# A change to a kernel

A Trainium2 kernel in raw Bass. Each change is traced through the code before it is run; then its result is given, and at the end why.

## The inputs

From the reference program:

~~~python
D_MODEL = 2048
BATCH = 1
SEQ = 256
DEPTH = 1
CHUNK = 64
EPS = 1e-6
ATTN_HEADS = 16
ATTN_KV_HEADS = 2
ATTN_HEAD_DIM = 64
ATTN_GROUP = ATTN_HEADS // ATTN_KV_HEADS
ATTN_WIDTH = ATTN_HEADS * ATTN_HEAD_DIM
ATTN_KV_WIDTH = ATTN_KV_HEADS * ATTN_HEAD_DIM
WINDOW = 128
WINDOW_CHUNKS = WINDOW // CHUNK
HG_WIDTH = D_MODEL - ATTN_WIDTH
HG_EXPAND = 128
HG_HEADS = HG_WIDTH // HG_EXPAND
HG_KEY_DIM = HG_EXPAND
HG_VAL_DIM = HG_WIDTH // HG_HEADS
HG_KEY_WIDTH = HG_HEADS * HG_KEY_DIM
D_MIX = ATTN_WIDTH + HG_WIDTH
D_FF = 5632
CONV_WIDTH = 3
SPLIT_SIZES = (ATTN_WIDTH, ATTN_KV_WIDTH, ATTN_KV_WIDTH, HG_KEY_WIDTH, HG_KEY_WIDTH, HG_WIDTH, HG_WIDTH)
SPLIT_POINTS = tuple(int(s) for s in np.cumsum(SPLIT_SIZES)[:-1])
D_IN_PROJ = int(sum(SPLIT_SIZES))
kernel_name = "hybrid_swa_hgrn2_convffn"
_drawn_inputs = setup_inputs
def setup_inputs(seed: int = 0) -> dict:
    key = jax.random.key(seed)
    ks = jax.random.split(key, 16)
    nrm = jax.random.normal
    return {
        "x": nrm(ks[0], (BATCH, SEQ, D_MODEL), jnp.float32),
        "attn_norm": 1.0 + 0.02 * nrm(ks[1], (DEPTH, D_MODEL), jnp.float32),
        "w_in": nrm(ks[2], (DEPTH, D_MODEL, D_IN_PROJ), jnp.float32) * D_MODEL ** -0.5,
        "q_norm": 1.0 + 0.02 * nrm(ks[3], (DEPTH, ATTN_HEAD_DIM), jnp.float32),
        "k_norm": 1.0 + 0.02 * nrm(ks[4], (DEPTH, ATTN_HEAD_DIM), jnp.float32),
        "attn_sinks": 0.5 * nrm(ks[5], (DEPTH, ATTN_HEADS), jnp.float32),
        "hg_lb_logits": 0.5 * nrm(ks[6], (DEPTH + 1, HG_KEY_WIDTH), jnp.float32),
        "hg_norm": 1.0 + 0.02 * nrm(ks[7], (DEPTH, HG_VAL_DIM), jnp.float32),
        "w_out": nrm(ks[8], (DEPTH, D_MIX, D_MODEL), jnp.float32) * D_MIX ** -0.5,
        "ffn_norm": 1.0 + 0.02 * nrm(ks[9], (DEPTH, D_MODEL), jnp.float32),
        "w_ffn_up": nrm(ks[10], (DEPTH, D_MODEL, 2 * D_FF), jnp.float32) * D_MODEL ** -0.5,
        "ffn_conv_w": nrm(ks[11], (DEPTH, CONV_WIDTH, 2 * D_FF), jnp.float32) * CONV_WIDTH ** -0.5,
        "ffn_conv_b": 0.01 * nrm(ks[12], (DEPTH, 2 * D_FF), jnp.float32),
        "w_ffn_down": nrm(ks[13], (DEPTH, D_FF, D_MODEL), jnp.float32) * D_FF ** -0.5,
    }
def setup_inputs(seed=0):
    import zlib
    import numpy as np
    out = dict(_drawn_inputs(seed))
    spreads = {}
    factors = {'attn_norm': 3.967,
     'q_norm': 8.0,
     'k_norm': 8.0,
     'attn_sinks': 8.0,
     'hg_norm': 6.236,
     'ffn_norm': 11.593,
     'ffn_conv_b': 24.499}
    for name, (base, spread) in spreads.items():
        noise = np.random.default_rng([zlib.crc32(name.encode()), seed]).standard_normal(out[name].shape)
        drawn = base * np.exp(spread * noise) if base else spread * noise
        out[name] = __import__('jax').numpy.asarray(drawn.astype(out[name].dtype))
    for name, factor in factors.items():
        out[name] = (out[name] * factor).astype(out[name].dtype)
    return out
~~~

## The kernel

This version passes the check below. Parts that the changes do not touch are left out, as marked.

~~~python
import concourse.bass as bass
from concourse import mybir
from contextlib import ExitStack
F32 = mybir.dt.float32
F32R = mybir.dt.float32r
I32 = mybir.dt.int32
ACT = mybir.ActivationFunctionType
ALU = mybir.AluOpType
AX = mybir.AxisListType.X
P = 128
D_MODEL, SEQ, CHUNK = 2048, 256, 64
EPS = 1e-6
HEADS, KV_HEADS, HEAD_DIM = 16, 2, 64
HG_HEADS, HG_DIM = 8, 128
D_FF, CONV = 5632, 3
KT = D_MODEL // P
KT_FF = D_FF // P
TT = SEQ // P
RING = 4
HALF_UNIT = 512
FREE = 1
BANK_PAIRS = 2
GC = 256
GT = 512
# ... lines 25 to 37 left out
UP_GROUPS = D_FF // GC
OUT_GROUPS = D_MODEL // GT
COLUMN_TILES = [slice(0, HALF), slice(HALF, P)]
NARROW_TILES = [slice(k, k + NARROW) for k in range(0, P, NARROW)]
CHUNKS = KT // 4
Q_F0 = 1 + Q_GROUPS
QUADS_OUT = KT // 8
# ... lines 45 to 51 stand in the diff
KEYS = 2 * P
PENALTIES = 12
FAR = -1e34
ROW = P * 4
EXP_MAX = 2.0 ** 62
FORGET_MIN = 2.0 ** -63
def hybrid_layer(nc, x, attn_norm, w_in, q_norm, k_norm, sinks, lb_logits, hg_norm, w_out,
                 ffn_norm, w_up, conv_w, conv_b, w_down, out):
    ctx = ExitStack()
    with ctx:
        def sb(name, shape, dt=F32):
            return ctx.enter_context(nc.sbuf_tensor(name, shape, dt))
        def sem(name):
            return ctx.enter_context(nc.semaphore(name))
        def align_next(name):
            start = nc.sbuf_base + -nc.sbuf_base % 32
            if start % ROW:
                sb(name, [P, (-start % ROW) // 4])
# ... lines 70 to 75 stand in the diff
        ident = sb("ident", [P, P])
        head_mean = sb("head_mean", [P, P])
        all_mean = sb("all_mean", [P, P])
        neg_sink = sb("neg_sink", [P, HEADS])
        sink = sb("sink", [P, HEADS])
        eps = sb("eps", [P, 1])
        rows = sb("rows", [P, 1 + 1 + CONV, P])
        N_SMALL = 2 * HG_HEADS + 3 + 2 * KT
# ... lines 84 to 104 left out
        def region(name, size):
            align_next("ahead_of_" + name)
            sb(name, [P, size // 4])
            return [nc.sbuf_base - size, nc.sbuf_base]
        def sb_at(place, name, shape, dt=F32):
            size = 4
            for n in shape[1:]:
                size *= n
            start = place[0]
            place[0] += size
            place[0] += -place[0] % ROW
            assert place[0] <= place[1], name
            return nc.alloc_sbuf_tensor_at(name, shape, dt, offset=start)
        small = region("small_region", 8448)
        place = list(small)
# ... lines 120 to 123 left out
        place = list(small)
        U = sb_at(place, "U", [P, 2, SEQ + 2])
        C = sb_at(place, "C", [P, 2, 2, SEQ])
        large = region("large_region", KT_FF * 2 * SEQ * 4)
        place = list(large)
# ... lines 129 to 149 left out
        penalty = sb_at(ahead_of_e, "penalty", [P, PENALTIES, KEYS])
        place = list(setup_place)
        apart = sb_at(place, "apart", [P, KEYS])
        place = [large[0] + KT // 2 * 2 * SEQ * 4, large[0] + KT * 2 * SEQ * 4]
        kz = sb_at(place, "kz", [P, KV_HEADS * 2, SEQ])
        vt = sb_at(place, "vt", [P, 3, P])
        QN = sb_at(place, "QN", [P, 2, SEQ])
        PR = sb_at(place, "PR", [P, 4, KEYS])
        top = sb_at(place, "top", [P, 4, TT])
        place = list(setup_place)
        PT = sb_at(place, "PT", [P, 2, 2, 2, 2, P])
        exp_sink = sb("exp_sink", [P, 2, TT, 4])
        den = sb("den", [P, 2, TT, 4])
        place = list(shared)
# ... lines 164 to 169 stand in the diff
        units_split = sem("units_split")
        units_used = sem("units_used")
        groups_evacuated = sem("groups_evacuated")
        x_loaded = [sem(f"x_loaded{t}") for t in range(TT)]
        second_gains_loaded = sem("second_gains_loaded")
        gains_loaded, small_loaded, conv_loaded = sem("gains_loaded"), sem("small_loaded"), sem("conv_loaded")
        ident_made, banks_cleared, mean_cleared, all_mean_made = (
            sem("ident_made"), sem("banks_cleared"), sem("mean_cleared"), sem("all_mean_made"))
        pool_done, masks_made, cols_made, params_made = (
            sem("pool_done"), sem("masks_made"), sem("cols_made"), sem("params_made"))
        setup_step, mask_step, dist_made = sem("setup_step"), sem("mask_step"), sem("dist_made")
        param_step, param_exp = sem("param_step"), sem("param_exp")
        rows_transposed, xk_cleared = sem("rows_transposed"), sem("xk_cleared")
        w_in_taken = sem("w_in_taken")
        half_hi, half_split = sem("half_hi"), sem("half_split")
        penalties_made, q_eps_from = sem("penalties_made"), sem("q_eps_from")
        x_squared, x_summed, x_rms, x_rs, row_spread, row_made = (
            sem("x_squared"), sem("x_summed"), sem("x_rms"), sem("x_rs"),
            sem("row_spread"), sem("row_made"))
        x_transposed, h_hi, h_lo, u_summed = (
            sem("x_transposed"), sem("h_hi"), sem("h_lo"), sem("u_summed"))
        att_squared, att_mean, att_ln, att_rs, k_normed = (
            sem("att_squared"), sem("att_mean"), sem("att_ln"), sem("att_rs"), sem("k_normed"))
        kz_made, v_transposed, vt_made = (
            sem("kz_made"), sem("v_transposed"), sem("vt_made"))
        scores_made, biased, max_made, top_made = (
            sem("scores_made"), sem("biased"), sem("max_made"), sem("top_made"))
        exp_made, p_transposed, pt_made, pv_made = (
            sem("exp_made"), sem("p_transposed"), sem("pt_made"), sem("pv_made"))
        sink_made, den_summed, den_inverted, p_scaled = (
            sem("sink_made"), sem("den_summed"), sem("den_inverted"), sem("p_scaled"))
        att_hi, att_lo = sem("att_hi"), sem("att_lo")
        sg_clamped, sg_exp, sg_ln, sg_made = (
            sem("sg_clamped"), sem("sg_exp"), sem("sg_ln"), sem("sg_made"))
        forget_scaled, forget_made, log_made, k_made, sum_made = (
            sem("forget_scaled"), sem("forget_made"), sem("log_made"), sem("k_made"), sem("sum_made"))
        exponents_made, decays_made, silu_q, q_scaled, silu_g = (
            sem("exponents_made"), sem("decays_made"), sem("silu_q"), sem("q_scaled"), sem("silu_g"))
        centre_made = sem("centre_made")
        halves_copied, halves_added = sem("halves_copied"), sem("halves_added")
        v_made, levels_made, st_written, st_turn, st_made, negated = (
            sem("v_made"), sem("levels_made"), sem("st_written"), sem("st_turn"), sem("st_made"),
            sem("negated"))
        o_made, o_squared, o_ln, o_rs = sem("o_made"), sem("o_squared"), sem("o_ln"), sem("o_rs")
        o_gated, o_turned, hg_hi, hg_lo = sem("o_gated"), sem("o_turned"), sem("hg_hi"), sem("hg_lo")
# ... lines 215 to 222 stand in the diff
        w_out_v = w_out.rearrange("(k p) n -> p k n", p=P)
        w_up_v = w_up.rearrange("(k p) n -> p k n", p=P)
        w_down_v = w_down.rearrange("(k p) n -> p k n", p=P)
        x_v = x.rearrange("(t p) n -> p t n", p=P)
        out_v = out.rearrange("(t p) n -> p t n", p=P)
        def pair_of(group):
            b = 2 * ((group + 1) % BANK_PAIRS)
            return bank[b], bank[b + 1]
        bank_x = [bank[4], bank[5], bank[6], bank[7], bank[1], bank[2], bank[3], bank[4]]
        X_BANKS = 7
        bank_rows = bank[5]
        bank_s, bank_p = bank[2:4], bank[4:6]
        low_banks, high_banks = [bank[0], bank[6]], [bank[1], bank[7]]
# ... lines 236 to 243 left out
        bank_scores = [bank[2:4], bank[4:6]]
        bank_o = bank[4]
        IG_QUADS = [Q_F0 + 4 * j + c for j in range(PAIRS) for c in (2, 3)]
        OF_I, OF_G = slice(0, GC), slice(GC, 2 * GC)
        CROSS, WITHIN = slice(P, 2 * P), 2 * P
        def loads_until(quad):
            if isinstance(quad, int):
                return quad + 1 + sum(q <= quad for q in IG_QUADS)
# ... lines 252 to 257 stand in the diff
        block = ctx.enter_context(nc.Block())
        @block.sync
        def _(sp):
            def load_unit(quad, i, view, row, rows_n, col, cols_n):
                sp.wait_ge(units_split, quad * RING + i + 1)
                sp.dma_start(raw[:, i, :].rearrange("p (k n) -> p k n", k=rows_n),
                             view[:, row:row + rows_n, bass.ds(col, cols_n)]).then_inc(loaded[i], 16)
            def load_channels(quad, view, col):
                for i in range(RING):
                    load_unit(quad, i, view, 4 * i, 4, col, GC)
            for t in range(TT):
                sp.dma_start(xt[:, t, :], x_v[:, t, :]).then_inc(x_loaded[t], 16)
# ... lines 270 to 272 left out
            for i in range(2):
                c = slice(i * HEAD_DIM, (i + 1) * HEAD_DIM)
                sp.dma_start(rows[Q_GAIN:Q_GAIN + 1, 0, c], q_norm).then_inc(small_loaded, 16)
                sp.dma_start(rows[K_GAIN:K_GAIN + 1, 0, c], k_norm).then_inc(small_loaded, 16)
            sp.dma_start(rows[HG_GAIN:HG_GAIN + 1, 0, :], hg_norm).then_inc(small_loaded, 16)
# ... lines 278 to 283 left out
            sp.dma_start(sink[:, :], sinks.broadcast_to([P, HEADS])).then_inc(conv_loaded, 16)
            with sp.Fori(0, Q_GROUPS) as g:
                load_channels(g + 1, w_in_v, g * GC + COL_Q)
            def load_i_and_g(quad, j):
                for u in range(2 * RING):
                    q, i = quad + u // RING, u % RING
                    sp.wait_ge(units_split, q * RING + i + 1)
                    for k in range(2):
                        sp.dma_start(raw[:, i, k * GT:(k + 1) * GT].rearrange("p (a n) -> p a n", a=2),
                                     w_ig_v[:, 2 * u + k, :, bass.ds(j * GC, GC)]).then_inc(loaded[i], 16)
            load_channels(Q_F0, w_in_v, COL_HF)
            load_channels(Q_F0 + 1, w_in_v, COL_HQ)
            with sp.Fori(0, PAIRS - 1) as j:
                load_i_and_g(j * 4 + Q_F0 + 2, j)
                load_channels(j * 4 + Q_F0 + 4, w_in_v, j * GC + COL_HF + GC)
                load_channels(j * 4 + Q_F0 + 5, w_in_v, j * GC + COL_HQ + GC)
            load_i_and_g(Q_OUT - 2, PAIRS - 1)
            with sp.Fori(0, OUT_GROUPS) as n:
                for c in range(QUADS_OUT):
                    for i in range(RING):
                        load_unit(n * QUADS_OUT + Q_OUT + c, i, w_out_v, 8 * c + 2 * i, 2, n * GT, GT)
# ... lines 305 to 315 stand in the diff
            pool.sem_inc(units_used, RING)
            pool.sem_inc(groups_evacuated, BANK_PAIRS)
            for s in (st_made, ab_made):
                pool.sem_inc(s, FREE)
            pool.memset(ident[:, :], 0.0).then_inc(setup_step, 1)
            pool.wait_ge(setup_step, 1)
            pool.affine_select(out=ident[:, :], in_=ident[:, :], compare_op=ALU.not_equal, fill=1.0,
# ... lines 323 to 359 left out
        def _(act):
# ... lines 361 to 365 left out
            def make_hi(quad, i):
                act.wait_ge(loaded[i], loads_until(quad) * 16)
                act.wait_ge(units_used, quad * RING + i + 1)
                act.copy(w_hi[:, i, :], raw[:, i, :]).then_inc(units_hi, 1)
# ... lines 370 to 394 left out
            act.wait_ge(loaded[0], loads_until(0) * 16)
            act.copy(w_hi[:, 0, 0:HALF_UNIT], raw[:, 0, 0:HALF_UNIT]).then_inc(half_hi, 1)
            act.copy(w_hi[:, 0, HALF_UNIT:], raw[:, 0, HALF_UNIT:]).then_inc(units_hi, 1)
# ... lines 398 to 418 left out
            def spread_row(n):
                act.wait_ge(row_spread, n + 1)
                act.copy(x_rms_row[:, :], bank[6][:, 0:SEQ]).then_inc(row_made, 1)
# ... lines 422 to 441 left out
            act.copy(vt[:, :, :].rearrange("p t c -> p (t c)"), bank_p[0][:, 0:3 * P]).then_inc(vt_made, 1)
            make_hi(2, 1)
            make_hi(2, 2)
            def copy_halves(quad, n, banks):
                act.wait_ge(units_used, (quad + 2) * RING)
# ... lines 447 to 452 left out
                for b in range(2):
                    act.copy(RS[:, b * SEQ:(b + 1) * SEQ], banks[b][:, SEQ:2 * SEQ]).then_inc(halves_copied, 1)
# ... lines 455 to 498 left out
            def sigmoid_exp(taken, src):
                act.wait_ge(w_in_taken, taken)
                act.activation(SG[:, :], src, ACT.Exp, scale=-1.0).then_inc(sg_exp, 1)
# ... lines 502 to 511 left out
            def q_slot(j, quad, attention_ends=False):
# ... lines 513 to 518 left out
                for h in range(2):
                    act.activation(FE[:, h, :], SG[:, h * SEQ:(h + 1) * SEQ], ACT.Identity,
                                   scale=one_lb[:, bass.ds(j * 2 + h, 1)],
                                   bias=lb[:, bass.ds(j * 2 + h, 1)]).then_inc(forget_scaled, 1)
# ... lines 523 to 555 left out
            def f_slot_of_next(j, quad, last=False):
                act.wait_ge(units_used, (quad + 1) * RING)
# ... lines 558 to 593 left out
            def second_norm(n):
                act.wait_ge(groups_evacuated, G_OUT + n + 1 + BANK_PAIRS)
# ... lines 596 to 620 left out
            def last_tap(n, ab, g):
                act.wait_ge(groups_evacuated, n + BANK_PAIRS + G_UP + 1)
                for c in range(2):
                    col = g * 2 + ab * (N_CONV // 2) + c
                    act.activation(C[:, ab, c, :], U[:, c, 2:SEQ + 2], ACT.Identity,
                                   scale=cols[:, bass.ds(col + conv_col(2), 1)],
                                   bias=cols[:, bass.ds(col + C_BIAS, 1)]).then_inc(tap2, 1)
# ... lines 628 to 637 left out
            def b_work(g, quad):
# ... lines 639 to 641 left out
                make_hi(quad, 2)
                act.wait_ge(ab_made, g + 1 + FREE)
                act.copy(gated[:, bass.ds(g * 2, 2), 0:SEQ], C[:, 1, :, :]).then_inc(gated_hi, 1)
                make_hi(quad, 3)
            with act.Fori(0, UP_GROUPS - 1) as g:
                a_work(g, g * 2 + Q_UP + 2)
# ... lines 648 to 668 stand in the diff
                dve.wait_ge(units_hi, quad * RING + i + 1)
                dve.tensor_tensor(w_lo[:, i, :], raw[:, i, :], w_hi[:, i, :].bitcast(F32), ALU.subtract)\
                    .then_inc(units_split, 1)
            def evacuate(group, n, units, dst):
                dve.wait_ge(units_used, units + RING)
                b0, b1 = pair_of(group)
                dve.tensor_reduce(dst[:, 0, :], b0[:, :].rearrange("p (h t) -> p t h", h=2), AX, ALU.add)
                dve.tensor_reduce(dst[:, 1, :], b1[:, :].rearrange("p (h t) -> p t h", h=2), AX, ALU.add)\
                    .then_inc(u_summed, 1)
                dve.wait_ge(u_summed, n + 1)
                dve.tensor_tensor(dst, dst, x_rms_row[:, :].rearrange("p (c t) -> p c t", c=1)
                                  .broadcast_to([P, 2, SEQ]), ALU.mult).then_inc(groups_evacuated, 1)
# ... lines 681 to 700 left out
            def take(quad, src, dst):
                dve.wait_ge(units_used, (quad + 2) * RING)
# ... lines 703 to 705 left out
            def take_halves(n, banks, dst):
                add_halves(n, banks, dst).then_inc(halves_added, 1)
# ... lines 708 to 726 left out
            dve.tensor_copy(cols[:, 0:KT], bank[0][:, 0:KT]).then_inc(cols_made, 1)
# ... lines 728 to 730 left out
            dve.tensor_tensor(w_lo[:, 0, 0:HALF_UNIT], raw[:, 0, 0:HALF_UNIT], w_hi[:, 0, 0:HALF_UNIT].bitcast(F32),
                              ALU.subtract).then_inc(half_split, 1)
            dve.wait_ge(units_hi, 1)
            dve.tensor_tensor(w_lo[:, 0, HALF_UNIT:], raw[:, 0, HALF_UNIT:], w_hi[:, 0, HALF_UNIT:].bitcast(F32),
                              ALU.subtract).then_inc(units_split, 1)
# ... lines 736 to 742 left out
            first, second = slice(0, CHUNK), slice(CHUNK, P)
            later = apart[first, P:KEYS]
            dve.tensor_scalar(later, far[first], float(CHUNK), None, ALU.add).then_inc(dist_made, 1)
# ... lines 746 to 750 left out
            dve.memset(dist[first, CHUNK:P], FAR).then_inc(dist_made, 1)
# ... lines 752 to 758 left out
            dve.tensor_reduce(ss[:, :], ss_part[:, :, 0:2], AX, ALU.add).then_inc(q_eps_from, 1)
            dve.wait_ge(q_eps_from, 1)
            dve.tensor_scalar(q_eps[:, :], ss[:, :], EPS / D_MODEL, EPS * EPS, ALU.mult, ALU.add).then_inc(x_summed, 1)
# ... lines 762 to 769 left out
            dve.tensor_tensor(lb_t[:, 2, :], l1, lb_t[:, 0, :], ALU.subtract).then_inc(param_step, 1)
            dve.wait_ge(param_exp, 1)
            dve.tensor_tensor(lb_t[:, 3, :], lb_t[:, 1, :], lb_t[:, 2, :], ALU.add).then_inc(param_step, 1)
# ... lines 773 to 777 left out
            dve.tensor_scalar(one_lb[:, :], lb[:, :], -1.0, 1.0, ALU.mult, ALU.add).then_inc(params_made, 1)
# ... lines 779 to 797 left out
            def bias_and_max(g, pair):
                first = g * 4 + 2 * pair
# ... lines 800 to 813 left out
                dve.wait_ge(biased, first + 2)
                if g:
                    dve.wait_ge(sink_made, first - 2)
# ... lines 817 to 892 left out
            def q_slot(j, quad, attention_ends=False):
# ... lines 894 to 929 left out
                dve.scalar_tensor_tensor(QB[:, :].rearrange("p (n w) -> p n w", w=BLOCK), in_blocks, 2.0,
                                         centre.broadcast_to([P, 2 * SEQ // BLOCK, BLOCK]),
                                         ALU.mult, ALU.subtract).then_inc(exponents_made, 1)
# ... lines 933 to 955 left out
            def gather_scores(j, h):
# ... lines 957 to 966 left out
                for l, w in enumerate(MASKED_LEVELS):
# ... lines 968 to 970 left out
                    dve.sem_inc(st_turn, 1)
# ... lines 972 to 977 left out
                dve.sem_inc(st_turn, 1)
# ... lines 979 to 1019 left out
            def add_to_x(group, units, n):
                dve.wait_ge(units_used, units + RING)
                c = bass.ds(n * GT, GT)
                for t in range(TT):
                    last = dve.tensor_tensor(xt[:, t, c], xt[:, t, c], pair_of(group)[t][:, :], ALU.add)
                last.then_inc(groups_evacuated, 1)
# ... lines 1026 to 1042 left out
            dve.wait_ge(x_squared, 2 * TT + TT * OUT_GROUPS)
            dve.tensor_reduce(ss[:, :], ss_part[:, :, :], AX, ALU.add).then_inc(x_summed, 1)
# ... lines 1045 to 1047 left out
            def taps(n, ab, g, quad):
                dst = U[:, :, 2:SEQ + 2]
                evacuate(G_UP + ab, n, (n + Q_UP + 1) * RING, dst)
                make_lo(quad, 0)
                for tap, before, after in ((1, tap2, tap1), (0, tap1, tap0)):
                    for c in range(2):
                        col = g * 2 + ab * (N_CONV // 2) + c + conv_col(tap)
                        dve.wait_ge(before, n * 2 + c + 1)
                        dve.scalar_tensor_tensor(C[:, ab, c, :], U[:, c, tap:tap + SEQ],
                                                 cols[:, bass.ds(col, 1)], C[:, ab, c, :],
                                                 ALU.mult, ALU.add).then_inc(after, 1)
# ... lines 1059 to 1063 left out
            def b_work(g, quad):
# ... lines 1065 to 1072 left out
                dve.tensor_tensor(gated[:, bass.ds(g * 2, 2), SEQ:2 * SEQ], C[:, 1, :, :],
                                  gated[:, bass.ds(g * 2, 2), 0:SEQ].bitcast(F32), ALU.subtract)\
                    .then_inc(gated_lo, 1)
                make_lo(quad, 3)
            with dve.Fori(0, UP_GROUPS - 1) as g:
                a_work(g, g * 2 + Q_UP + 2)
# ... lines 1079 to 1098 stand in the diff
                return pe.transpose(dst, src, ident[0:n, 0:n])
            def keep_busy(times):
                for _ in range(times):
                    pe.matmul(bank[7][:, 0:P], all_mean[:, :], all_mean[:, :], start=True, stop=True)
            def turn_x(n, t):
                for i in range(2):
                    last = transpose(bank_x[n][:, i * SEQ + t * P:i * SEQ + (t + 1) * P],
                                     xt[:, t, (2 * n + i) * P:(2 * n + i + 1) * P])
                if t == TT - 1:
                    last.then_inc(x_transposed, 1)
            def second_norm(n):
                pe.wait_ge(groups_evacuated, G_OUT + n + 1 + BANK_PAIRS)
# ... lines 1111 to 1117 left out
            def unit_channels(quad, i, banks, in_the_middle=None):
                pe.wait_ge(units_split, quad * RING + i + 1 + RING)
# ... lines 1120 to 1141 left out
                last.then_inc(units_used, 1)
            def k_tile_w_in(i, tile, k, dst):
                x_hi, x_lo = hs[:, tile, 0:SEQ], hs[:, tile, SEQ:2 * SEQ]
                for b in range(2):
                    c = slice(k * GC + b * P, k * GC + (b + 1) * P)
                    o = dst[:, b * SEQ:(b + 1) * SEQ]
                    pe.matmul(o, w_hi[:, i, c], x_hi, start=(tile == 0 and b == 0), stop=False,
                              skip_group_check=True)
                    pe.matmul(o, w_hi[:, i, c], x_lo, start=False, stop=False, skip_group_check=True)
                    last = pe.matmul(o, w_lo[:, i, c], x_hi, start=False, stop=(tile == KT - 1),
                                     skip_group_check=True)
                return last
            def unit_w_in(quad, i, dst):
                pe.wait_ge(units_split, quad * RING + i + 1 + RING)
# ... lines 1156 to 1162 stand in the diff
                    for k in range(2):
                        hi, lo = w_hi[:, i, k * GT:(k + 1) * GT], w_lo[:, i, k * GT:(k + 1) * GT]
                        x_hi = src[:, k0 + k, t * P:(t + 1) * P]
                        x_lo = src[:, k0 + k, SEQ + t * P:SEQ + (t + 1) * P]
# ... lines 1167 to 1174 stand in the diff
            pe.wait_ge(ident_made, 1)
            pe.wait_ge(banks_cleared, 1)
            pe.wait_ge(gains_loaded, 16)
            transpose(bank[0][:, 0:KT], rows[0:KT, 0, :], KT).then_inc(rows_transposed, 1)
            keep_busy(3)
            pe.wait_ge(x_loaded[0], 16)
# ... lines 1181 to 1185 left out
            def first_unit(i):
                for k in range(4):
                    if k == 0:
# ... lines 1189 to 1191 left out
                        else:
                            pe.wait_ge(units_split, i + 1 + RING)
                    if k == 2:
                        pe.wait_ge(h_lo, 2 * i + 2)
                        if i == 0:
                            pe.wait_ge(units_split, 1 + RING)
                    last = k_tile_w_in(i, 4 * i + k, k, bank[0])
                last.then_inc(units_used, 1)
# ... lines 1200 to 1287 left out
            def attention(g, quad):
                dst = banks_att[quad]
# ... lines 1290 to 1307 left out
            def unit_i_and_g(quad, i, j, u):
                pe.wait_ge(units_split, quad * RING + i + 1 + RING)
                for t in range(TT):
                    for k in range(2):
                        hi, lo = w_hi[:, i, k * GT:(k + 1) * GT], w_lo[:, i, k * GT:(k + 1) * GT]
                        x_hi = hs[:, 2 * u + k, t * P:(t + 1) * P]
                        x_lo = hs[:, 2 * u + k, SEQ + t * P:SEQ + (t + 1) * P]
# ... lines 1315 to 1318 left out
                last.then_inc(units_used, 1)
# ... lines 1320 to 1413 left out
            for n in range(OUT_GROUPS):
                pe.wait_ge(groups_evacuated, G_OUT + n + 1)
                for u in range(KT // 2):
                    if n == 0 and 2 * u >= KT // 2:
                        pe.wait_ge(hg_lo, u - KT // 4 + 1)
# ... lines 1419 to 1425 left out
            def turn_last():
                second_norm(OUT_GROUPS - 1)
            pe.wait_ge(groups_evacuated, G_UP + 1)
            for i in range(RING):
                pe.wait_ge(h_lo, (CHUNKS + i + 1) * TT)
                unit_channels(Q_UP, i, pair_of(G_UP), turn_last if i == 1 else None)
            pe.wait_ge(groups_evacuated, G_UP + 2)
            for i in range(RING):
                unit_channels(Q_UP + 1, i, pair_of(G_UP + 1))
                if i == 0:
                    spread_rms(1)
            with pe.Fori(1, UP_GROUPS) as g:
                for ab in range(2):
# ... lines 1439 to 1453 stand in the diff
def kernel(**inputs):
    import numpy as _np
    import concourse.bacc as _bacc
    from concourse import mybir as _mybir
    from concourse.bass_utils import run_bass_kernel_spmd as _run
    nc = _bacc.Bacc("TRN2", target_bir_lowering=False, num_devices=1)
# ... lines 1460 to 1471 left out
~~~

## The check

Each version is built for the chip and then run in the instruction-level simulator with its race detector on. The run must end, and the outputs must be finite and agree with the reference within bounds. A version can fail by a data race, a semaphore race, a deadlock, NaN or inf, wrong values, a read of memory that it has not written, or a refusal by the build. The simulator fills memory that was never written with NaN and refuses most reads of bytes that still belong to an earlier tile.

## Change 1, to the kernel above

~~~diff
--- before.py
+++ after.py
@@ -45,7 +45,10 @@
 Q_OUT = Q_F0 + 4 * PAIRS
 Q_UP = Q_OUT + QUADS_OUT * OUT_GROUPS
 Q_DOWN = Q_UP + 2 * UP_GROUPS
-DOWN_UNITS = KT_FF // 2
+QUADRUPLES = KT_FF // 2
+COLUMN_PAIRS = OUT_GROUPS // 2
+SEVEN_PRODUCTS = list(range(6, 20, 2))
+SEVENS = len(SEVEN_PRODUCTS)
 G_OUT = 0
 G_UP = G_OUT + OUT_GROUPS
 G_DOWN = G_UP + 2 * UP_GROUPS
@@ -70,6 +73,7 @@
         align_next("ahead_of_tiles")
         xt = sb("xt", [P, TT, D_MODEL])
         hs = sb("hs", [P, KT, 2 * SEQ], F32R)
+        hs_region = [nc.sbuf_base - KT * 2 * SEQ * 4, nc.sbuf_base]
         raw = sb("raw", [P, RING, 1024])
         w_hi = sb("w_hi", [P, RING, 1024], F32R)
         w_lo = sb("w_lo", [P, RING, 1024], F32R)
@@ -164,6 +168,23 @@
         squares = sb_at(place, "squares", [P, TT, D_MODEL])
         place = list(large)
         gated = sb_at(place, "gated", [P, KT_FF, 2 * SEQ], F32R)
+        place = list(small)
+        t_hi = sb_at(place, "t_hi", [P, 4, GT], F32R)
+        place = list(small)
+        whole = sb_at(place, "whole", [P, 2, 4, P])
+        sums = sb_at(place, "sums", [P, 2, 4, P])
+        place = list(hs_region)
+        s_hi = sb_at(place, "s_hi", [P, SEVENS, 4, P], F32R)
+        s_lo = sb_at(place, "s_lo", [P, SEVENS, 4, P], F32R)
+        t13_place = list(place)
+        t13 = sb_at(place, "t13", [P, 2, GT])
+        t13_lo = sb_at(t13_place, "t13_lo", [P, 2, GT], F32R)
+        t24_place = region("t24_region", 2 * GT * 4)
+        place = list(t24_place)
+        t24 = sb_at(place, "t24", [P, 2, GT])
+        place = list(t24_place)
+        t24_lo = sb_at(place, "t24_lo", [P, 2, GT], F32R)
+        partial = rows[:, 0:4, :].rearrange("p a b -> p (a b)")
         bank = [ctx.enter_context(nc.psum_tensor(f"bank{i}", [P, 512], F32)) for i in range(8)]
         loaded = [sem(f"loaded{i}") for i in range(RING)]
         units_hi = sem("units_hi")
@@ -215,8 +236,14 @@
         u_cleared, tap2, tap1, tap0 = sem("u_cleared"), sem("tap2"), sem("tap1"), sem("tap0")
         silu_a, ab_made, gated_hi, gated_lo = (
             sem("silu_a"), sem("ab_made"), sem("gated_hi"), sem("gated_lo"))
-        first_tile_done = sem("first_tile_done")
-        last_added = sem("last_added")
+        summed_step, s_made, s_rounded, s_split = (
+            sem("summed_step"), sem("s_made"), sem("s_rounded"), sem("s_split"))
+        plain_split, t2_made, t4_made = sem("plain_split"), sem("t2_made"), sem("t4_made")
+        t13_made, t13_hi, t24_hi, t13_split, t24_split, t_used = (
+            sem("t13_made"), sem("t13_hi"), sem("t24_hi"), sem("t13_split"), sem("t24_split"), sem("t_used"))
+        partial_copied, partial_step, q5_added, merged = (
+            sem("partial_copied"), sem("partial_step"), sem("q5_added"), sem("merged"))
+        bank_done, out_added = sem("bank_done"), sem("out_added")
         stored = sem("stored")
         w_in_v = w_in.rearrange("(k p) n -> p k n", p=P)
         w_ig_v = w_in[:, COL_HI:COL_HG + HG_HEADS * HG_DIM].rearrange("(k p) (a n) -> p k a n", p=P, a=2)
@@ -252,6 +279,26 @@
             return quad + 1 + len(IG_QUADS)
         def level_columns(l):
             return l // 4, (l % 4) * P
+        def is_seven(kp):
+            return kp in SEVEN_PRODUCTS
+        def seven_of(pair, kp):
+            return pair * SEVENS + SEVEN_PRODUCTS.index(kp)
+        def first_unit_of(pair, kp):
+            return Q_DOWN * RING + 2 * (pair * QUADRUPLES + kp)
+        sums_of = [[bank[4], bank[5], bank[6], bank[7]], [bank[0], bank[1], bank[2], bank[3]]]
+        def bank_c(pair, t, b):
+            return sums_of[pair][2 * t + b]
+        def bank_p1(pair):
+            return sums_of[1 - pair][0]
+        def bank_q5(pair):
+            return sums_of[1 - pair][1]
+        def bank_p6(pair):
+            return sums_of[1 - pair][2]
+        def bank_p7(pair):
+            return sums_of[1 - pair][3]
+        def out_columns(pair, b):
+            return slice((2 * pair + b) * GT, (2 * pair + b + 1) * GT)
+        LAST_BANKS = [(b, t) for b in range(2) for t in range(TT)]
         def halves(ap, width):
             v = ap.rearrange("p (n two w) -> p n two w", two=2, w=width)
             return v[:, :, 0, :], v[:, :, 1, :]
@@ -305,11 +352,11 @@
             with sp.Fori(0, UP_GROUPS) as g:
                 load_channels(g * 2 + Q_UP, w_up_v, g * GC)
                 load_channels(g * 2 + Q_UP + 1, w_up_v, g * GC + D_FF)
-            with sp.Fori(0, OUT_GROUPS // 2) as m:
-                for v in range(2 * DOWN_UNITS):
-                    n, u = divmod(v, DOWN_UNITS)
-                    load_unit(m * (2 * DOWN_UNITS // RING) + Q_DOWN + v // RING, v % RING,
-                              w_down_v, 2 * u, 2, m * (2 * GT) + n * GT, GT)
+            for pair in range(COLUMN_PAIRS):
+                for kp in range(QUADRUPLES):
+                    for r in range(2):
+                        unit = first_unit_of(pair, kp) + r
+                        load_unit(unit // RING, unit % RING, w_down_v, 2 * kp + r, 1, pair * 2 * GT, 2 * GT)
         @block.gpsimd
         def _(pool):
             pool.sem_inc(units_split, RING)
@@ -648,21 +695,56 @@
                 b_work(g, g * 2 + Q_UP + 3)
             a_work(UP_GROUPS - 1, Q_DOWN)
             b_work(UP_GROUPS - 1, Q_DOWN + 1)
-            def store(n):
-                act.wait_ge(groups_evacuated, n + BANK_PAIRS + G_DOWN + 1)
-                act.dma_start(out_v[:, :, bass.ds(n * GT, GT)], xt[:, :, bass.ds(n * GT, GT)])\
-                    .then_inc(stored, 16)
-            for n in range(OUT_GROUPS):
-                for u in range(n * DOWN_UNITS, (n + 1) * DOWN_UNITS):
-                    if u >= 2 * RING:
-                        make_hi(Q_DOWN + u // RING, u % RING)
-                    if n and u == n * DOWN_UNITS + 2 * RING:
-                        store(n - 1)
-            c = slice((OUT_GROUPS - 1) * GT, OUT_GROUPS * GT)
-            for t in range(TT):
-                act.wait_ge(last_added, t + 1)
+            def hi_of_four(pair, kp):
+                for r in range(2):
+                    unit = first_unit_of(pair, kp) + r
+                    make_hi(unit // RING, unit % RING)
+            def hi_of_sums(c):
+                act.wait_ge(s_made, c + 1)
+                n = min(2, SEVENS - 2 * c)
+                act.copy(s_hi[:, 2 * c:2 * c + n, :, :], sums[:, 0:n, :, :]).then_inc(s_rounded, 1)
+            def hi_of_plain(pair, kp):
+                unit, s = first_unit_of(pair, kp), seven_of(pair, kp)
+                i = unit % RING
+                act.wait_ge(loaded[i], loads_until(unit // RING) * 16)
+                act.wait_ge(loaded[i + 1], loads_until(unit // RING) * 16)
+                act.wait_ge(units_used, unit + 2)
+                act.copy(w_hi[:, i:i + 2, :].rearrange("p k n -> p (k n)")[:, GT:4 * GT],
+                         raw[:, i:i + 2, :].rearrange("p k n -> p (k n)")[:, GT:4 * GT]).then_inc(units_hi, 2)
+            def hi_of_summed(pair, kp):
+                s = seven_of(pair, kp)
+                act.wait_ge(t13_made, s + 1)
+                act.copy(t_hi[:, 0:2, :], t13[:, :, :]).then_inc(t13_hi, 1)
+                act.wait_ge(t4_made, s + 1)
+                act.copy(t_hi[:, 2:4, :], t24[:, :, :]).then_inc(t24_hi, 1)
+            def copy_partial(pair):
+                act.wait_ge(t_used, (pair + 1) * SEVENS)
+                act.copy(partial, bank_p1(pair)[:, :]).then_inc(partial_copied, 1)
+            def hi_of(pair, kp):
+                if is_seven(kp):
+                    hi_of_plain(pair, kp)
+                    hi_of_summed(pair, kp)
+                else:
+                    hi_of_four(pair, kp)
+            for pair in range(COLUMN_PAIRS):
+                for kp in range(QUADRUPLES):
+                    if pair == 0 and kp < 4:
+                        if kp:
+                            hi_of_sums(kp - 1)
+                        continue
+                    hi_of(pair, kp)
+                    if pair == 0 and kp == 4:
+                        hi_of_sums(3)
+                    if kp == QUADRUPLES - 2:
+                        copy_partial(pair)
+                    if pair == 1 and kp == 2:
+                        act.wait_ge(out_added, 4)
+                        act.dma_start(out_v[:, :, 0:2 * GT], xt[:, :, 0:2 * GT]).then_inc(stored, 16)
+            for n, (b, t) in enumerate(LAST_BANKS):
+                c = out_columns(1, b)
+                act.wait_ge(out_added, 4 + n + 1)
                 act.dma_start(out_v[:, t, c], xt[:, t, c]).then_inc(stored, 16)
-            act.wait_ge(stored, 16 * (OUT_GROUPS - 1 + TT))
+            act.wait_ge(stored, 16 * (1 + len(LAST_BANKS)))
         @block.vector
         def _(dve):
             def make_lo(quad, i):
@@ -1079,20 +1161,111 @@
                 b_work(g, g * 2 + Q_UP + 3)
             a_work(UP_GROUPS - 1, Q_DOWN)
             b_work(UP_GROUPS - 1, Q_DOWN + 1)
-            for n in range(OUT_GROUPS):
-                for u in range(n * DOWN_UNITS, (n + 1) * DOWN_UNITS):
-                    if u >= 2 * RING:
-                        make_lo(Q_DOWN + u // RING, u % RING)
-                    if n and u == n * DOWN_UNITS + RING - 1:
-                        add_to_x(G_DOWN + n - 1, Q_DOWN * RING + n * DOWN_UNITS, n - 1)
-            c = slice((OUT_GROUPS - 1) * GT, OUT_GROUPS * GT)
-            for t in range(TT):
-                if t == 0:
-                    dve.wait_ge(first_tile_done, OUT_GROUPS)
+            def lo_of_four(pair, kp):
+                for r in range(2):
+                    unit = first_unit_of(pair, kp) + r
+                    make_lo(unit // RING, unit % RING)
+            def sums_of_activations(c):
+                n = min(2, SEVENS - 2 * c)
+                first = 2 * SEVEN_PRODUCTS[2 * c]
+                of_pairs = gated[:, first:first + 4 * n, :].bitcast(F32).rearrange("p (a k) n -> p a k n", k=4)
+                blocks = whole[:, 0:n, :, :]
+                if c:
+                    dve.wait_ge(s_rounded, c)
+                dve.wait_ge(gated_lo, UP_GROUPS)
+                dve.tensor_tensor(blocks.rearrange("p a (k t) m -> p a k (t m)", k=2),
+                                  of_pairs[:, :, 0:2, 0:SEQ], of_pairs[:, :, 0:2, SEQ:2 * SEQ], ALU.add)\
+                    .then_inc(summed_step, 1)
+                dve.wait_ge(summed_step, 3 * c + 1)
+                dve.tensor_tensor(sums[:, 0:n, 0:2, :], blocks[:, :, 0:2, :],
+                                  blocks.rearrange("p a (k t) m -> p a k t m", k=2)[:, :, :, 1, :], ALU.subtract)\
+                    .then_inc(summed_step, 1)
+                dve.wait_ge(summed_step, 3 * c + 2)
+                dve.tensor_tensor(sums[:, 0:n, 2, :], sums[:, 0:n, 1, :], blocks[:, :, 0, :], ALU.subtract)\
+                    .then_inc(summed_step, 1)
+                dve.wait_ge(summed_step, 3 * c + 3)
+                dve.tensor_tensor(sums[:, 0:n, 3, :], sums[:, 0:n, 2, :], blocks[:, :, 2, :], ALU.add)\
+                    .then_inc(s_made, 1)
+            def lo_of_sums(c):
+                n = min(2, SEVENS - 2 * c)
+                dve.wait_ge(s_rounded, c + 1)
+                dve.tensor_tensor(s_lo[:, 2 * c:2 * c + n, :, :], sums[:, 0:n, :, :],
+                                  s_hi[:, 2 * c:2 * c + n, :, :].bitcast(F32), ALU.subtract).then_inc(s_split, 1)
+            def lo_of_seven(pair, kp):
+                unit, s = first_unit_of(pair, kp), seven_of(pair, kp)
+                i = unit % RING
+                quadruple = raw[:, i:i + 2, :].rearrange("p k n -> p (k n)").rearrange("p (b n) -> p b n", b=4)
+                plain = slice(GT, 4 * GT)
+                dve.wait_ge(units_hi, unit + 2)
+                dve.tensor_tensor(w_lo[:, i:i + 2, :].rearrange("p k n -> p (k n)")[:, plain],
+                                  raw[:, i:i + 2, :].rearrange("p k n -> p (k n)")[:, plain],
+                                  w_hi[:, i:i + 2, :].rearrange("p k n -> p (k n)")[:, plain].bitcast(F32),
+                                  ALU.subtract).then_inc(plain_split, 1)
+                dve.wait_ge(loaded[i], loads_until(unit // RING) * 16)
+                dve.wait_ge(loaded[i + 1], loads_until(unit // RING) * 16)
+                dve.wait_ge(t_used, s)
+                dve.tensor_tensor(t13[:, :, :], quadruple[:, 1:3, :],
+                                  quadruple[:, 0:1, :].broadcast_to([P, 2, GT]), ALU.add).then_inc(t13_made, 1)
+                dve.wait_ge(t13_made, s + 1)
+                dve.sem_inc(units_split, 1)
+                dve.tensor_tensor(t24[:, 0, :], t13[:, 0, :], quadruple[:, 2, :], ALU.add).then_inc(t2_made, 1)
+                dve.wait_ge(t2_made, s + 1)
+                dve.tensor_tensor(t24[:, 1, :], t24[:, 0, :], quadruple[:, 3, :], ALU.add).then_inc(t4_made, 1)
+                dve.wait_ge(t13_hi, s + 1)
+                dve.tensor_tensor(t13_lo[:, :, :], t13[:, :, :], t_hi[:, 0:2, :].bitcast(F32), ALU.subtract)\
+                    .then_inc(t13_split, 1)
+                dve.wait_ge(t4_made, s + 1)
+                dve.sem_inc(units_split, 1)
+                dve.wait_ge(t24_hi, s + 1)
+                dve.tensor_tensor(t24_lo[:, :, :], t24[:, :, :], t_hi[:, 2:4, :].bitcast(F32), ALU.subtract)\
+                    .then_inc(t24_split, 1)
+            def lo_of(pair, kp):
+                if is_seven(kp):
+                    lo_of_seven(pair, kp)
                 else:
-                    dve.wait_ge(units_used, Q_DOWN * RING + OUT_GROUPS * DOWN_UNITS + RING)
-                dve.tensor_tensor(xt[:, t, c], xt[:, t, c], pair_of(G_DOWN + OUT_GROUPS - 1)[t][:, :], ALU.add)\
-                    .then_inc(last_added, 1)
+                    lo_of_four(pair, kp)
+            def merge(pair):
+                c0, c1 = out_columns(pair, 0), out_columns(pair, 1)
+                dve.wait_ge(t_used, (pair + 1) * SEVENS)
+                dve.tensor_tensor(xt[:, 0, c1], xt[:, 0, c1], bank_p1(pair)[:, :], ALU.add)
+                dve.tensor_tensor(xt[:, 0, c0], xt[:, 0, c0], bank_q5(pair)[:, :], ALU.add).then_inc(q5_added, 1)
+                dve.wait_ge(partial_copied, pair + 1)
+                dve.tensor_tensor(partial, partial, bank_p6(pair)[:, :], ALU.add).then_inc(partial_step, 1)
+                dve.tensor_tensor(xt[:, 1, c0], xt[:, 1, c0], bank_q5(pair)[:, :], ALU.add).then_inc(q5_added, 1)
+                dve.wait_ge(partial_step, pair * 2 + 1)
+                dve.wait_ge(q5_added, pair * 2 + 1)
+                dve.tensor_tensor(xt[:, 0, c0], xt[:, 0, c0], partial, ALU.subtract)
+                dve.tensor_tensor(partial, partial, bank_p7(pair)[:, :], ALU.add).then_inc(partial_step, 1)
+                dve.wait_ge(partial_step, pair * 2 + 2)
+                dve.wait_ge(q5_added, pair * 2 + 2)
+                dve.tensor_tensor(xt[:, 1, c1], xt[:, 1, c1], partial, ALU.add)
+                dve.tensor_tensor(xt[:, 1, c0], xt[:, 1, c0], partial, ALU.subtract).then_inc(merged, 1)
+            def add_last(pair):
+                dve.wait_ge(merged, pair + 1)
+                for n, (b, t) in enumerate(LAST_BANKS):
+                    c = out_columns(pair, b)
+                    if n < len(LAST_BANKS) - 1:
+                        dve.wait_ge(bank_done, pair * (len(LAST_BANKS) - 1) + n + 1)
+                    else:
+                        dve.wait_ge(units_used, first_unit_of(pair, QUADRUPLES - 1) + 2 + RING)
+                    dve.tensor_tensor(xt[:, t, c], xt[:, t, c], bank_c(pair, t, b)[:, :], ALU.add)\
+                        .then_inc(out_added, 1)
+            for pair in range(COLUMN_PAIRS):
+                for kp in range(QUADRUPLES):
+                    if pair == 0 and kp < 4:
+                        if kp:
+                            sums_of_activations(kp - 1)
+                            lo_of_sums(kp - 1)
+                        continue
+                    lo_of(pair, kp)
+                    if pair == 0 and kp == 4:
+                        sums_of_activations(3)
+                        lo_of_sums(3)
+                    if kp == QUADRUPLES - 2:
+                        merge(pair)
+                    if pair == 1 and kp == 0:
+                        add_last(0)
+            add_last(1)
         @block.tensor
         def _(pe):
             def transpose(dst, src, n=P):
@@ -1156,7 +1329,7 @@
                 for k in range(4):
                     last = k_tile_w_in(i, 4 * i + k, k, dst)
                 last.then_inc(units_used, 1)
-            def unit_tokens(quad, i, group, src, k0, k_all, signal_first_tile=False):
+            def unit_tokens(quad, i, group, src, k0, k_all):
                 pe.wait_ge(units_split, quad * RING + i + 1 + RING)
                 banks = pair_of(group)
                 for t in range(TT):
@@ -1167,8 +1340,6 @@
                         pe.matmul(banks[t][:, :], x_hi, hi, start=(k0 + k == 0), stop=False)
                         pe.matmul(banks[t][:, :], x_hi, lo, start=False, stop=False)
                         last = pe.matmul(banks[t][:, :], x_lo, hi, start=False, stop=(k0 + k == k_all - 1))
-                    if t == 0 and signal_first_tile:
-                        last.then_inc(first_tile_done, 1)
                 last.then_inc(units_used, 1)
             pe.wait_ge(all_mean_made, 1)
             keep_busy(10)
@@ -1439,15 +1610,59 @@
                     pe.wait_ge(groups_evacuated, g * 2 + ab + G_UP + 1)
                     for i in range(RING):
                         unit_channels(g * 2 + ab + Q_UP, i, pair_of(G_UP + ab))
-            with pe.Fori(0, OUT_GROUPS // 2) as m:
-                for v in range(2 * DOWN_UNITS):
-                    n, u = divmod(v, DOWN_UNITS)
-                    if u == 0:
-                        pe.wait_ge(groups_evacuated, m * 2 + n + G_DOWN + 1)
-                    if v == DOWN_UNITS - 1:
+            def three(dst, x_hi, x_lo, hi, lo, start, stop):
+                pe.matmul(dst[:, :], x_hi, hi, start=start, stop=False)
+                pe.matmul(dst[:, :], x_hi, lo, start=False, stop=False)
+                return pe.matmul(dst[:, :], x_lo, hi, start=False, stop=stop)
+            def of_gated(tile, t):
+                return (gated[:, tile, t * P:(t + 1) * P], gated[:, tile, SEQ + t * P:SEQ + (t + 1) * P])
+            def four(pair, kp):
+                for r in range(2):
+                    unit = first_unit_of(pair, kp) + r
+                    i = unit % RING
+                    pe.wait_ge(units_split, unit + 1 + RING)
+                    for b in range(2):
+                        c = slice(b * GT, (b + 1) * GT)
+                        for t in range(TT):
+                            last = three(bank_c(pair, t, b), *of_gated(2 * kp + r, t), w_hi[:, i, c], w_lo[:, i, c],
+                                         kp == 0 and r == 0, kp == QUADRUPLES - 1 and r == 1)
+                            if kp == QUADRUPLES - 1 and r == 1 and (b, t) != LAST_BANKS[-1]:
+                                last.then_inc(bank_done, 1)
+                    last.then_inc(units_used, 1)
+            def seven(pair, kp):
+                unit, s = first_unit_of(pair, kp), seven_of(pair, kp)
+                i, n = unit % RING, SEVEN_PRODUCTS.index(kp)
+                c0, c1 = slice(0, GT), slice(GT, 2 * GT)
+                first, final = n == 0, n == SEVENS - 1
+                sum_3, sum_1, sum_2, minus_sum_4 = [(s_hi[:, n, m, :], s_lo[:, n, m, :]) for m in range(4)]
+                pe.wait_ge(plain_split, s + 1)
+                three(bank_p1(pair), *of_gated(2 * kp, 0), w_hi[:, i, c1], w_lo[:, i, c1], first, final)\
+                    .then_inc(units_used, 1)
+                three(bank_c(pair, 0, 1), *of_gated(2 * kp + 1, 0), w_hi[:, i + 1, c1], w_lo[:, i + 1, c1], False, False)
+                pe.wait_ge(s_split, n // 2 + 1)
+                three(bank_c(pair, 0, 0), *minus_sum_4, w_hi[:, i + 1, c0], w_lo[:, i + 1, c0], False, False)\
+                    .then_inc(units_used, 1)
+                pe.wait_ge(t13_split, s + 1)
+                three(bank_q5(pair), *sum_1, t_hi[:, 0, :], t13_lo[:, 0, :], first, final)
+                three(bank_p7(pair), *sum_3, t_hi[:, 1, :], t13_lo[:, 1, :], first, final)
+                pe.wait_ge(t24_split, s + 1)
+                three(bank_p6(pair), *sum_2, t_hi[:, 2, :], t24_lo[:, 0, :], first, final)
+                three(bank_c(pair, 1, 1), *of_gated(2 * kp + 1, 1), t_hi[:, 3, :], t24_lo[:, 1, :], False, False)\
+                    .then_inc(t_used, 1)
+            for pair in range(COLUMN_PAIRS):
+                for kp in range(QUADRUPLES):
+                    if pair == 0 and kp == SEVEN_PRODUCTS[0]:
+                        pe.wait_ge(groups_evacuated, G_DOWN + BANK_PAIRS)
+                    if pair == 0 and kp == QUADRUPLES - 1:
                         pe.wait_ge(gated_lo, UP_GROUPS)
-                    unit_tokens(m * (2 * DOWN_UNITS // RING) + Q_DOWN + v // RING, v % RING,
-                                G_DOWN + n, gated, 2 * u, KT_FF, signal_first_tile=(u == DOWN_UNITS - 1))
+                    if pair == 1 and kp == 0:
+                        pe.wait_ge(merged, 1)
+                    if pair == 1 and kp == SEVEN_PRODUCTS[0]:
+                        pe.wait_ge(out_added, 4)
+                    if is_seven(kp):
+                        seven(pair, kp)
+                    else:
+                        four(pair, kp)
 _INS = ["x", "attn_norm", "w_in", "q_norm", "k_norm", "attn_sinks", "hg_lb_logits", "hg_norm", "w_out",
         "ffn_norm", "w_ffn_up", "ffn_conv_w", "ffn_conv_b", "w_ffn_down"]
 _LAYER = {"w_in", "w_out", "w_ffn_up", "ffn_conv_w", "w_ffn_down"}
~~~

### Trace

1. Hunks in order.
 - Constants: `QUADRUPLES`=22, `COLUMN_PAIRS`=2, `SEVEN_PRODUCTS`=6,8,…,18, `SEVENS`=7.
 - `hs_region`: the bytes of `hs`.
 - Overlays: `t_hi`, `whole`, `sums` on `small`; `s_hi`, `s_lo`, `t13`, `t13_lo` on `hs`; a new 4 KiB `t24_region`; `partial` on `rows`.
 - Semaphores: two removed, about eighteen added.
 - Bank helpers: `sums_of` splits the banks into 4-7 and 0-3.
 - SP: down loads become one 128-row tile by 1024 columns per unit.
 - ACT, DVE, PE: the down projection becomes plain quadruples plus a seven-product scheme, with `merge`, `add_last` and new stores.
 - `unit_tokens` loses `first_tile_done`.

2. Overlay sizes. `hs` holds 16*512*4 = 32768 bytes. `s_hi` and `s_lo` take 7*4*128*4 = 14336 each, and `t13` takes 4096: exactly 32768. `small` has 8448; `t_hi` takes 8192, and `whole` plus `sums` 8192. `t24_region` adds 4096 plus alignment to SBUF. The whole total needs left-out allocations, so it cannot be formed.

3. Is the algebra right? With token blocks A_tk and weight blocks B_kb, `sums` slots are A00-A10, A10-A11, A10-A11-A00 and A10-A11-A00+A01. `t13` is B00+B01 and B00+B10; `t24` is S = B00+B01+B10 and S+B11. Then p1=A00·B01, q5=(A10-A11)(B00+B01), p6=(A10-A11-A00)S, p7=(A00-A10)(B00+B10).
 - C00: q5-(p1+p6) gives A00B00+A00B10-(A10-A11)B10; adding slot 3 times B10 leaves A00B00+A01B10.
 - C10: q5-(p1+p6+p7) gives A10B00+A11B10.
 - C11: p1+p6+p7 = A10B01-A11·S; adding A11(S+B11) leaves A10B01+A11B11.
 - C01: p1+A01B11.
 All four are correct, and the signs in `merge` match.

4. Indices of the activation sums. For c=0, `first`=12 and four tiles per `a`: tiles 12,13 and 16,17 are used, matching kp 6 and 8. c=1 starts at 20. c=3 has n=1 and starts at 36, tiles 36,37 for kp 18. `summed_step` reaches 3, 6, 9, 12 and the waits use 3c+1 to 3c+3. `s_rounded >= c` protects `sums` from ACT; DVE's own earlier readers precede on its FIFO queue, with later semaphore waits. This agrees.

5. Are `U`, `C` and `hs` dead when overwritten? DVE does `dve.wait_ge(gated_lo, UP_GROUPS)` before `whole`; the last `gated_lo` follows ACT's `gated_hi` read of `C` and every tap. `s_hi` follows `s_made`, hence the last evacuation, which waited for PE's up-projection matmuls. `t_hi` overwrites `sums` only after `t13_made`, issued on DVE after `lo_of_sums(3)`. These overwrites are ordered.

6. Ring counts. Let unit = Q_DOWN*4+2(pair*22+kp), so i is 0 or 2. The first two quads (kp 0-3) are split by `a_work` and `b_work`, matching `continue`. SP's reload of unit+4 waits `units_split` = unit+5, counting the initial 4. In a seven the first increment follows `t13_made`, after blocks 0 and 1 are consumed; the second follows `t4_made`, after blocks 2 and 3. `act.wait_ge(units_used, unit + 2)` covers PE's use of both previous slots. PE's first `units_used` follows the only read of `w_hi[:, i]`; its second follows both reads of slot i+1. Block 0 is not rounded into `w_hi`, but no seven product reads that half.

7. Could the in-place residuals destroy a source? `t13_lo` waits `t13_hi`, and DVE's `t24[:, 0, :]` read finished at `t2_made`. `t24_lo` waits `t24_hi`. Refill waits `t_used >= s`, PE's last read. ACT's `t_hi` writes follow `t13_made` and so inherit that wait. No unordered reuse appears.

8. Was a needed wait lost at kp 0? The old `groups_evacuated` wait at group start is gone. PE's final up iteration waited G_UP+44, which with the initial 2 means 42 groups evacuated; DVE had by then finished `b_work(19)`, so tiles 0-39 exist. Kp 0-5 read tiles 0-11 and write banks 4-7, not the up pairs in 0-3. At kp 6 PE waits all evacuations, so `b_work(20)` is complete and tiles 40,41 are ready for kp 20. Kp 21 waits all `gated_lo`. The removed wait is not missed.

9. Bank handover. Pair 1 writes banks 0-3 at kp 0 after `merged >= 1`, whose chain includes ACT's copy through `partial_copied`. At kp 6 it writes banks 4-7 after `out_added >= 4`. `bank_done` counts three per pair in `(b, t)` order; the fourth bank uses `units_used` = first unit+6. Starts occur once per bank and each product is 512 fp32, one bank.

10. Merge chain. `q5_added` takes 2 per pair, as does `partial_step`; every read-modify-write of `xt` or `partial` that follows a dependent write waits. ACT's pair 1 copy waits `t_used` 14, which is behind PE's `merged` wait, so `partial` is free. Any `rows` uses after setup would sit in left-out lines.

11. One suspicion remains. After the same `t_used` count, ACT does `act.copy(partial, bank_p1(pair)[:, :])` while DVE adds `bank_p1(pair)[:, :]` into `xt[:, 0, c1]`; nothing orders the two reads. The Trainium skill's page on PSUM says a ScalarE read with a VectorE read of one bank and quadrant also collides on the chip. No bytes are written, so this is not a race in the ordinary read/write sense; whether this simulator flags two reads is not shown. It stays an open risk.

12. Deadlock trial. ACT at pair 0 kp 20 waits `t_used` 7, needing kp 18's `t24_split`, already fed by earlier ACT and DVE work. DVE's `add_last(0)` at pair 1 kp 0 needs PE's kp 21, whose weights were split earlier. ACT's store waits `out_added` 4, behind that. Final `stored` is 16*5 against five DMAs. No cycle is found.

13. `then_inc(units_hi, 2)` steps a compute semaphore by 2. The Trainium skill's overview lists compute semaphores as incrementing by 1. The counts are consistent, and the printed lines do not show a refusal.

14. Weighing: the arithmetic, counts and overlays hold. The riskiest access by data is the reuse of `hs` and `small`, closed for `hs` by the last evacuation, which waited for PE's up-projection matmuls, and for `small` by `dve.wait_ge(gated_lo, UP_GROUPS)`. The read-read bank overlap in step 11 is the main way to fail, followed by the unformed space total. The forecast is a pass, with a bank conflict as the alternative.

Verdict before the run: it passes the check (chance of passing: 66 in 100).

### Result

The version failed with a data race.

~~~text
PsumBankConflict: PSUM bank conflict (core 0): Activation READ(bank0) and the earlier DVE READ(bank0) both use PSUM bank 0, partitions 0-31, and nothing orders them: the earlier instruction is DVE instruction #1169 and engine Activation is only synchronized with DVE instructions through #1164.
Prior Instruction I-3538 : DVE TensorTensor wait:S[t_used]>=7 out=[dt.float32@xt_set+512:[[4096, 128], [1, 512]]] in=[dt.float32@xt_set+512:[[4096, 128], [1, 512]], dt.float32@bank0_set:[[512, 128], [1, 512]]] op=AluOpType.add 
Current Instruction I-1944 : ACT TensorCopy wait:S[t_used]>=7 out=[dt.float32@rows_set:[[640, 128], [1, 512]]] in=[dt.float32@bank0_set:[[512, 128], [1, 512]]]  update:S[partial_copied]++1
~~~

## Trying a fix

Step 11 found it: bank 0 is `bank_p1(0)`. DVE #1169 is the add in `merge`; Activation's read is `copy_partial`, synchronized only through #1164. Both wait `t_used` >= 7. The add must follow `partial_copied`, already awaited in `merge`, so no new semaphore is needed.

~~~diff
--- before.py
+++ after.py
@@ -1228,7 +1228,7 @@
                 c0, c1 = out_columns(pair, 0), out_columns(pair, 1)
                 dve.wait_ge(t_used, (pair + 1) * SEVENS)
-                dve.tensor_tensor(xt[:, 0, c1], xt[:, 0, c1], bank_p1(pair)[:, :], ALU.add)
                 dve.tensor_tensor(xt[:, 0, c0], xt[:, 0, c0], bank_q5(pair)[:, :], ALU.add).then_inc(q5_added, 1)
                 dve.wait_ge(partial_copied, pair + 1)
+                dve.tensor_tensor(xt[:, 0, c1], xt[:, 0, c1], bank_p1(pair)[:, :], ALU.add)
                 dve.tensor_tensor(partial, partial, bank_p6(pair)[:, :], ALU.add).then_inc(partial_step, 1)
                 dve.tensor_tensor(xt[:, 1, c0], xt[:, 1, c0], bank_q5(pair)[:, :], ALU.add).then_inc(q5_added, 1)
~~~

DVE now reads `bank_p1` only after ACT's copy has completed, in both pairs, and `merged` still follows both reads before PE reuses the bank. `add_last` waits `merged`, so the moved update of `xt` is finished first. No count or allocation changes, and `copy_partial` waits for nothing in `merge`, so no cycle arises. Pair 1 and the numerical bounds were not yet reached; its counts and bank handovers recount correctly, so a pass is likely. Chance of passing: 86 in 100.

The patched version passed the check.

The run confirms that with the `bank_p1` add behind `partial_copied` the check passes for both pairs, outputs included; the patched version was not run on a chip. The patch cures the fault and gives up only the overlap of that add with ACT's copy. "The add must follow `partial_copied`" is too strong: ACT's copy could instead wait for the add. "`copy_partial` waits for nothing in `merge`" holds within one pair; through PE, pair 1's copy waits for `merged`.

## Why change 1 failed

The deciding rule comes from the Trainium skill's page on PSUM and the message together: two engines on one bank and quadrant must be ordered, and two reads count. Before the change the printed lines had DVE alone read the down projection's banks, in `add_to_x` and the last addition, while ACT stored from `xt`.

By the PSUM page, a run on a chip would go wrong if the reads overlap: ScalarE-read against VectorE-read raised `PSUM_COLLISION`, and colliding readers mostly got wrong data. On a chip: not run.

The trace in hindsight. Step 11 found the exact pair of reads and kept it as an open risk, with the remark that "No bytes are written, so this is not a race in the ordinary read/write sense". The check reported this PSUM bank conflict as a data race. The false step is step 14: it forecast a pass and ranked the conflict as an alternative, although step 11 had found that nothing orders the two reads.

Step 9 checked the handover of banks between pairs through `partial_copied` but not the two readers of `bank_p1` within one pair. Step 4 holds: `dve.wait_ge(s_rounded, c)` covers ACT's read of `sums`, and DVE's own read in `lo_of_sums` stands in its queue ahead of the operation whose `summed_step` the next write of `sums` waits for.

Step 13's doubt, `then_inc(units_hi, 2)`, is not a fault for this check: the patched version keeps it.

To carry over. When a change lets two of TensorE, ScalarE and VectorE access the same PSUM bank and quadrant, look for waits that order one access after the other, directly or through another engine. Two reads need this order too, and a wait of both engines on the same semaphore count does not give it.
